# A change to a kernel

A Trainium2 kernel in raw Bass. Each change is traced through the code before it is run; then its result is given, and at the end why.

## The inputs

From the reference program:

~~~python
D_MODEL = 1024
BATCH = 1
SEQ = 1024
DEPTH = 1
N_MLSTM_HEADS = 4
MLSTM_WIDTH = D_MODEL // 2
V_HEAD_DIM = MLSTM_WIDTH // N_MLSTM_HEADS
QK_HEAD_DIM = V_HEAD_DIM // 2
QK_WIDTH = N_MLSTM_HEADS * QK_HEAD_DIM
N_GATES = 4 * N_MLSTM_HEADS
CHUNK = 128
N_FOURIER_GROUPS = 4
FOURIER_WIDTH = D_MODEL - MLSTM_WIDTH
FOURIER_GROUP_DIM = FOURIER_WIDTH // N_FOURIER_GROUPS
MIX_WIDTH = MLSTM_WIDTH + FOURIER_WIDTH
IN_SPLITS = [QK_WIDTH, QK_WIDTH, MLSTM_WIDTH, MLSTM_WIDTH, FOURIER_WIDTH, N_GATES]
IN_COLS = sum(IN_SPLITS)
D_FF = 4 * D_MODEL
N_MOD = 6
ALPHA = (2 * DEPTH) ** 0.25
BETA = (8 * DEPTH) ** -0.25
LN_EPS = 1e-5
_first_inputs = first_inputs
_narrow_inputs = first_inputs
DEPTH_2 = 2
N_HEADS = 8
QK_NOPE = 128
QK_ROPE = 64
V_HEAD = 128
Q_LORA = 384
KV_LORA = 256
ATTN_WIDTH = N_HEADS * V_HEAD
ROPE_THETA = 10000.0
Q_BLOCK = 128
CONV_WIDTH = D_MODEL
CONV_K = 31
RMS_EPS = 1e-6
N_MIXERS = 2
N_MLA = (DEPTH_2 + 1) // 2
N_CONV = DEPTH_2 // 2
HEAD_DIM = 64
def setup_inputs(seed=0):
    out = dict(first_inputs(seed))
    for name, value in second_inputs(seed + 1).items():
        if name != "x":
            out[name + "_2"] = value
    for name, value in third_inputs(seed + 2).items():
        if name != "x":
            out[name + "_3"] = value
    return out
def setup_inputs(seed=0):
    import zlib
    import numpy as np
    out = dict(_drawn_inputs(seed))
    spreads = {}
    factors = {}
    for name, (base, spread) in spreads.items():
        noise = np.random.default_rng([zlib.crc32(name.encode()), seed]).standard_normal(out[name].shape)
        drawn = base * np.exp(spread * noise) if base else spread * noise
        out[name] = __import__('jax').numpy.asarray(drawn.astype(out[name].dtype))
    for name, factor in factors.items():
        out[name] = (out[name] * factor).astype(out[name].dtype)
    return out
~~~

## The kernel

This version passes the check below. Parts that the changes do not touch are left out, as marked.

~~~python
from contextlib import ExitStack
import concourse.bass as bass
from concourse import mybir
F32 = mybir.dt.float32
I32 = mybir.dt.int32
ALU = mybir.AluOpType
ACT = mybir.ActivationFunctionType
AX = mybir.AxisListType
P = 128
SEQ = 1024
D = 1024
NT = SEQ // P
DT = D // P
# ... lines 14 to 19 left out
    def __init__(self, sem, names, rounds=1, base=0):
        self.sem, self.names, self.rounds, self.turn, self.base = sem, names.split(), rounds, 0, base
    def did(self, name):
        assert self.names[self.turn % len(self.names)] == name, (name, self.names, self.turn)
        self.turn += 1
        return self.sem, 1
    def after(self, i, name):
        return self.sem, self.base + i * len(self.names) + (self.names.index(name) + 1)
# ... lines 28 to 43 left out
ALPHA_1 = 2.0 ** 0.25
# ... lines 45 to 59 left out
def build(nc, io, out):
    with ExitStack() as ctx:
        def sb(name, shape, dt=F32):
            return ctx.enter_context(nc.sbuf_tensor(name, shape, dt))
        def sem(name):
            return ctx.enter_context(nc.semaphore(name))
        X = sb("X", [P, DT, SEQ])
        H = sb("H", [P, DT, SEQ])
        ABC = sb("ABC", [P, 3 * DT, SEQ])
        A, B, C = ABC[:, 0:DT, :], ABC[:, DT:2 * DT, :], ABC[:, 2 * DT:3 * DT, :]
        Af, Bf, Cf, Hf = (t[:, :, :].rearrange("p m t -> p (m t)") for t in (A, B, C, H))
        ring = sb("ring", [P, RING, SLOT])
        params = sb("params", [P, N_PARAMS])
        kept = sb("kept", [P, 2048])
        ident = sb("ident", [P, P])
# ... lines 75 to 81 left out
        bank = ctx.enter_context(nc.psum_tensor("bank", [P, 8, HALF], F32))
# ... lines 83 to 90 left out
        x_landed = [sem(f"x_landed{m}") for m in range(DT)]
        ones_ready = sem("ones_ready")
        out_written = [sem(f"out_written{n}") for n in range(2)]
        def steps(tag, names, rounds=1):
            return Steps(sem(tag), names, rounds)
# ... lines 96 to 148 left out
        def norm_steps(slot, kind, names):
            if (slot, kind) not in norm_kinds:
                norm_kinds[slot, kind] = [sem(f"norm{slot}_{kind}"), 0]
# ... lines 152 to 155 left out
        class Norm:
# ... lines 157 to 183 left out
            def col(self, what, j):
                return norm_cols[:, self.slot % 2, 16 * j + 4 * what:16 * j + 4 * what + 4]
# ... lines 186 to 222 left out
        def norm_std(act, N, j, eps):
# ... lines 224 to 232 left out
            nc.scalar.activation(N.col(3, j), src, ACT.Sqrt, bias=eps, scale=float(DT) / N.n).then_inc(*N.std.did(f"{j}"))
        def norm_rstd(v, N, j):
            if N.centred:
# ... lines 236 to 239 left out
                nc.vector.tensor_tensor(N.col(2, j), N.col(1, j), N.col(1, j), ALU.mult).then_inc(*N.small.did(f"msq{j}"))
                v.wait_ge(*N.small.after(0, f"msq{j}"))
                nc.vector.tensor_tensor(N.col(2, j), N.col(0, j), N.col(2, j), ALU.subtract).then_inc(*N.small.did(f"var{j}"))
                v.wait_ge(*N.small.after(0, f"var{j}"))
                nc.vector.tensor_scalar(N.col(2, j), N.col(2, j), 0.0, None, ALU.max).then_inc(*N.small.did(f"floor{j}"))
            if N.twin:
                v.wait_ge(*N.stat.after(0, f"{j}"))
                nc.vector.tensor_copy(N.col(1, j), bank[:, N.banks[0] + j, 0:4]).then_inc(*N.small.did(f"moved{j}"))
                v.wait_ge(*N.small.after(0, f"moved{j}"))
                v.wait_ge(*N.twin.small.after(0, f"rstd{j}"))
                nc.vector.tensor_tensor(N.col(2, j), N.col(1, j), N.twin.col(0, j), ALU.mult).then_inc(*N.small.did(f"once{j}"))
                v.wait_ge(*N.small.after(0, f"once{j}"))
                nc.vector.tensor_tensor(N.col(2, j), N.col(2, j), N.twin.col(0, j), ALU.mult).then_inc(*N.small.did(f"twice{j}"))
            v.wait_ge(*N.std.after(0, f"{j}"))
            nc.vector.reciprocal(N.col(0, j), N.col(3, j)).then_inc(*N.small.did(f"rstd{j}"))
            if N.twin:
                v.wait_ge(*N.small.after(0, f"rstd{j}"))
                nc.vector.tensor_tensor(N.col(0, j), N.col(0, j), N.twin.col(0, j), ALU.mult).then_inc(*N.small.did(f"both{j}"))
# ... lines 258 to 281 left out
        def norm_affine(act, N, j, k, dst, gain, bias, func=ACT.Identity):
            act.wait_ge(*N.out.after(0, f"o{j}_{k}"))
            nc.scalar.activation(dst, dst, func, scale=gain, bias=bias).then_inc(*N.done.did(f"{j}_{k}"))
# ... lines 285 to 294 left out
        def chain_std(act, N, j, eps):
            act.wait_ge(*N.stat.after(0, f"{j}"))
            row = norm_sums[:, 0, j, :]
            if N.centred:
# ... lines 299 to 301 left out
                nc.scalar.activation(row, row, ACT.Sqrt, bias=eps).then_inc(*N.std.did(f"{j}"))
            else:
                nc.scalar.activation(row, bank[:, 2 * j, :], ACT.Sqrt, bias=eps).then_inc(*N.std.did(f"{j}"))
# ... lines 305 to 314 left out
        def in_sequence(kind, names, rounds=1):
            if kind not in sequences:
                sequences[kind] = [sem(kind), 0]
# ... lines 318 to 321 left out
        class Seven:
# ... lines 323 to 334 left out
            def weights(self, j, which, part):
# ... lines 336 to 338 left out
            def did(self, what, j):
                return self.dve.did(f"{what}_{j}")
            def after(self, j, what):
                return self.dve.after(0, f"{what}_{j}")
# ... lines 343 to 360 left out
        def seven_product(S, j, slot, lhs, rhs, start=True):
# ... lines 362 to 365 left out
        def seven_products(pe, S, j, rhs, free, ready={}, beside=None):
# ... lines 367 to 376 left out
            seven_product(S, j, 0, S.weights(j, 0, 0), b11).then_inc(products_done, 1)
            before("p2")
            seven_product(S, j, 1, S.weights(j, 0, 1), b21).then_inc(products_done, 1)
# ... lines 380 to 395 left out
            seven_product(S, j, 4, S.weights(j, 1, 1), t4, start=False).then_inc(products_done, 1)
# ... lines 397 to 403 left out
        if 1 in BLOCKS:
            c_row = C[:, 7, :]
            c_landed = sem("c_landed")
            ada_landed = [sem(f"ada_landed{n}") for n in range(4)]
# ... lines 408 to 425 left out
            gates_landed = sem("gates_landed")
            fourier_landed = sem("fourier_landed")
            gate_products = steps("gate_products", "both")
            folds = steps("folds", " ".join(f"even{g} odd{g}" for g in range(4)))
# ... lines 430 to 434 left out
            rows_act = steps("rows_scalar", "i z abs exp ln r_wi r_wk r_em r_dec")
            rows_dve = steps("rows_vector", "reset1 reset2 logf zero cumf cumb mf mb ends1 ends2 prev r c wi last wk dec cols decay")
            rows_pe = steps("rows_tensor", "c wk em decay")
            lstm_landed = sem("lstm_landed")
            cell_zero = steps("cell_zero", "zeroed")
            CELLS = 2 * NT
# ... lines 441 to 450 stand in the diff
            head_dve = steps("heads_vector", " ".join(f"stats{c} aggr{c}" for c in ripe[:6]) + " rstd_early "
                             + "sum0 stats0 aggr0 sum7 stats7 aggr7 rstd_late norm0 " + " ".join(f"gate{c}" for c in gate_order[:4])
                             + " norm7 " + " ".join(f"gate{c}" for c in gate_order[4:]))
            head_act = steps("heads_scalar", "std_early norm3 norm2 norm4 norm5 std_late norm1 norm6")
            head_pe = steps("heads_tensor", " ".join(f"turn{c}" for c in gate_order))
            head_cols_ready = steps("heads_recip", "r_early r_late")
            scaled_x = steps("scaled_x", "x1")
            x_again = sem("x_again")
# ... lines 459 to 464 left out
            first_squared = sem("first_squared")
            hid = A
# ... lines 467 to 476 left out
            gate_w = Cf[:, 0:SEQ].rearrange("p (k n) -> p k n", k=DT)
            chan_dft = kept[:, 0:2 * P]
            spectra = Hf[:, 0:4 * SEQ].rearrange("p (s g n) -> p s g n", s=4, g=4)
            folded = norm_sums.rearrange("p w j t -> p (w j) t")
            folded_in = [kept[:, 2 * P + g * HALF:2 * P + (g + 1) * HALF] if g < 2 else folded[:, g, :] for g in range(4)]
# ... lines 482 to 484 left out
            R = 64
            RC = 36
            row = lambda k: Cf[0:R, k * SEQ:(k + 1) * SEQ]
            r_i, r_z, r_t, r_f, r_b, r_c, r_r, r_wi = (row(k) for k in range(8))
            r_m, r_wk, r_em = r_z, r_i, r_f
# ... lines 490 to 495 stand in the diff
            decays = small[:, 48:80].rearrange("p (n c) -> p n c", n=4)
            recips = small[:, 80:96].rearrange("p (k h) -> p k h", k=4)
            at = 0
            def carve(n, shape=None, **kw):
# ... lines 500 to 512 stand in the diff
            head_stats = head_cols[:, 0:48].rearrange("p (b h k) -> p b h k", b=2, h=4)
            at_ripe = {c: n for n, c in enumerate(ripe)}
            head_mv = head_cols[:, 64:128].rearrange("p (n h k) -> p n h k", n=NT, h=4)
            head_std = head_cols[:, 128:160].rearrange("p (n h) -> p n h", n=NT)
# ... lines 517 to 522 stand in the diff
                return i, d, c, slice(c * P, (c + 1) * P)
        def chain_tensor(pe, name, N1, N2):
            def sums(j, *tiles_):
                for k in tiles_:
                    chain_sum(pe, N2, j, k, half_of(C, k, j), half_of(X, k, j))
            pe.wait_ge(*taken(name))
            sums(0, 0, 1, 2)
            norm_stat(pe, N1, 1)
            sums(0, 3, 4)
            norm_spread(pe, N1, 1)
            sums(0, 5, 6, 7)
            sums(1, *range(DT))
        def chain_scalar(act, name, N1, N2, eps1, eps2, gain, bias, summed, gain2=None, bias2=None):
            def affine(j, *tiles_):
                for k in tiles_:
                    norm_affine(act, N1, j, k, half_of(X, k, j), gain(k), bias(k))
# ... lines 539 to 611 left out
        def b1_gpsimd(pool):
# ... lines 613 to 638 left out
            nc.gpsimd.tensor_tensor(quarter(H, 0, 1), quarter(H, 0, 1), quarter(H, 0, 0), ALU.subtract).then_inc(*rhs_proj.did("t1"))
            for j in range(1, 7):
                seven_lhs(pool, S, j, "s1", "s2", "s3", "s4")
            pool.wait_ge(*S.done(6, 4))
            pool.dma_start(X[:, :, :], io["x"]).then_inc(x_again, 16)
            pool.wait_ge(*channel_dft.all())
            pool.dma_start(kept[:, 0:14 * P], io["lstm_const"]).then_inc(lstm_landed, 16)
# ... lines 646 to 654 stand in the diff
            pool.wait_ge(x_again, 16)
            def head_sums_of(i):
# ... lines 657 to 676 stand in the diff
            pool.wait_ge(*residual_ready.after(0, "sum"))
            nc.gpsimd.tensor_tensor(t3_up, quarter(H, 1, 1), quarter(H, 0, 1), ALU.subtract).then_inc(*rhs_up.did("t3"))
            pool.wait_ge(*rhs_up.after(0, "t3"))
            nc.gpsimd.tensor_tensor(t2_up, t3_up, quarter(H, 0, 0), ALU.add).then_inc(*rhs_up.did("t2"))
# ... lines 681 to 686 left out
            def hidden_sums(g, q):
                low, high = (lambda h: half_of(hid, q, h)), (lambda h: half_of(hid, q + 4, h))
# ... lines 689 to 693 left out
                nc.gpsimd.tensor_tensor(t3_down[:, q], high(1), low(1), ALU.subtract).then_inc(*rhs_down.did("t3"))
                pool.wait_ge(*rhs_down.after(i, "t3"))
                nc.gpsimd.tensor_tensor(t2_down[:, q], t3_down[:, q], low(0), ALU.add).then_inc(*rhs_down.did("t2"))
                nc.gpsimd.tensor_tensor(low(1), low(1), low(0), ALU.subtract).then_inc(*rhs_down.did("t1"))
# ... lines 698 to 700 left out
                nc.gpsimd.tensor_tensor(t4_down[:, q], high(0), t2_down[:, q], ALU.subtract).then_inc(*rhs_down.did("t4"))
# ... lines 702 to 707 left out
        def b1_tensor(pe):
# ... lines 709 to 772 left out
            pe.wait_ge(*rows_act.after(0, "r_em"))
# ... lines 774 to 782 left out
            for g in range(4):
# ... lines 784 to 786 left out
                for s in range(4):
# ... lines 788 to 790 left out
                    nc.tensor.matmul(odd, spectra[:, s, g, P:2 * P], ring[:, (t0 + s) % RING, HALF:2 * HALF],
                                     start=(s == 0), stop=(s == 3), skip_group_check=True)
                for s in range(4):
                    mm = nc.tensor.matmul(odd[:, 0:1], spectra[:, s, g, 0:P], par("alternate"), start=False, stop=(s == 3),
                                          skip_group_check=True)
                if g == 3:
                    mm.then_inc(products_done, 8)
                else:
                    mm.then_inc(*position_dft.did(f"g{g}"))
            pe.wait_ge(lstm_landed, 16)
            pe.wait_ge(*rows_act.all())
            for n in range(4):
                mm = nc.tensor.matmul(bank[:, 7, n * NT:(n + 1) * NT], sel_pair[:, n, :], ends[:, 3, :],
                                      start=True, stop=True)
            mm.then_inc(*rows_pe.did("decay"))
            pe.wait_ge(*taken("dft"))
            pe.wait_ge(*rows_dve.all())
            pe.wait_ge(*cell_zero.all())
# ... lines 809 to 820 stand in the diff
                    mm = nc.tensor.matmul(bank[:, 1, q * P:(q + 1) * P], sel_pair[:, 2 * d + q, :], r_wi[:, now], start=True, stop=True)
                mm.then_inc(*cell_pe.did(f"bcast{n}"))
# ... lines 823 to 835 stand in the diff
                    mm = nc.tensor.transpose(bank[:, 1, 256 + q * P:256 + (q + 1) * P], A[:, 2 + q, now], ident[:, :])
                mm.then_inc(*cell_pe.did(f"keys{n}"))
            def cell_back(n):
                i, d, c, now = cell_of(n)
                pe.wait_ge(*cell_dve.after(0, f"probs{n}"))
                if n:
# ... lines 842 to 858 stand in the diff
                    cell_front(n + 1)
                if n >= 0:
                    cell_back(n)
            def head_turn(c):
# ... lines 863 to 865 left out
                for h in range(4):
                    mm = nc.tensor.transpose(bank[:, turn_bank[c], h * P:(h + 1) * P], sums[:, 0, c, h * P:(h + 1) * P], ident[:, :])
                mm.then_inc(*head_pe.did(f"turn{c}"))
            def first_pair(h, src, first):
                for m in range(2):
                    s = START["mix"][0] + m
                    landed(pe, s, s)
                    for k in range(first, first + 4):
                        mm = nc.tensor.matmul(bank[:, 2 * m + h, :], ring[:, s % RING, k * P:(k + 1) * P], half_of(src, k, h),
                                              start=(k == 4), stop=(k == 3), skip_group_check=True)
                    if first == 0:
                        mm.then_inc(products_done, 1)
            pe.wait_ge(*cell_act.after(0, f"keys{CELLS - 1}"))
            pe.wait_ge(*cell_dve.after(0, f"probs{CELLS - 1}"))
            first_pair(0, B, 4)
            pe.wait_ge(*cell_act.all())
            pe.wait_ge(*cell_dve.all())
# ... lines 883 to 916 left out
        def b1_scalar(act):
# ... lines 918 to 937 left out
            nc.scalar.activation(r_i, gate_rows(0), ACT.Identity, bias=par("b_gate")[0:R]).then_inc(*rows_act.did("i"))
            nc.scalar.activation(r_z, gate_rows(R), ACT.Identity, bias=par("b_gate")[R:2 * R]).then_inc(*rows_act.did("z"))
# ... lines 940 to 944 left out
            for j in range(7):
# ... lines 946 to 951 left out
                if j == 3:
                    act.wait_ge(*ada_dve.all())
                    act.wait_ge(*rows_act.after(0, "z"))
                    nc.scalar.activation(r_t, r_z, ACT.Abs).then_inc(*rows_act.did("abs"))
                    act.wait_ge(*rows_act.after(0, "abs"))
                    nc.scalar.activation(r_t, r_t, ACT.Exp, scale=-1.0).then_inc(*rows_act.did("exp"))
                    act.wait_ge(*rows_act.after(0, "exp"))
                    nc.scalar.activation(r_t, r_t, ACT.Ln, bias=1.0).then_inc(*rows_act.did("ln"))
            act.wait_ge(*rows_dve.after(0, "wi"))
            nc.scalar.activation(r_wi, r_wi, ACT.Exp).then_inc(*rows_act.did("r_wi"))
            act.wait_ge(*rows_dve.after(0, "wk"))
            nc.scalar.activation(r_wk, r_wk, ACT.Exp).then_inc(*rows_act.did("r_wk"))
            nc.scalar.activation(r_em, r_m, ACT.Exp, scale=-1.0).then_inc(*rows_act.did("r_em"))
            act.wait_ge(*rows_dve.after(0, "dec"))
            nc.scalar.activation(ends[:, 3, :], ends[:, 3, :], ACT.Exp).then_inc(*rows_act.did("r_dec"))
            for s in (2, 3):
                for b, half in enumerate(("low", "high")):
# ... lines 969 to 976 left out
            def head_norm(c):
                n = at_ripe[c]
                for h in range(4):
                    last = nc.scalar.activation(sums[:, 0, c, h * P:(h + 1) * P], sums[:, 0, c, h * P:(h + 1) * P], ACT.Identity,
                                                scale=head_rstd[:, n, h:h + 1], bias=head_bias[:, n, h:h + 1])
                last.then_inc(*head_act.did(f"norm{c}"))
            for n in range(-1, CELLS):
# ... lines 984 to 1006 stand in the diff
            nc.scalar.activation(head_std[:, 0:4], head_mv[:, 0:4, :, 1], ACT.Sqrt, bias=eps_ln).then_inc(*head_act.did("std_early"))
            act.wait_ge(*head_dve.after(0, "rstd_early"))
            for c in (3, 2, 4, 5):
                head_norm(c)
            act.wait_ge(*head_dve.after(0, "aggr7"))
            nc.scalar.activation(head_std[:, 4:8], head_mv[:, 4:8, :, 1], ACT.Sqrt, bias=eps_ln).then_inc(*head_act.did("std_late"))
# ... lines 1013 to 1017 left out
            take(act, "up0", lambda ps, m, h: nc.scalar.activation(
                half_of(hid, 4 * m, h), ps, ACT.Relu, bias=par("b_ff1", 4 * m)), 0, 2)
            for j, (name, q) in enumerate(ff_pairs):
# ... lines 1021 to 1026 left out
        def b1_vector(v):
# ... lines 1028 to 1063 left out
            def rows_reset():
                v.wait_ge(*ada_dve.all())
                nc.vector.memset(r_r, 1.0).then_inc(*rows_dve.did("reset1"))
# ... lines 1067 to 1069 left out
            def rows_log():
                v.wait_ge(*rows_act.after(0, "ln"))
# ... lines 1072 to 1084 left out
            def rows_ends():
                v.wait_ge(*rows_dve.after(0, "mb"))
                for rows, last_at in ((slice(0, 4), P - 1), (slice(32, 36), 0)):
                    nc.vector.tensor_copy(ends[rows, 0, :], chunked(r_b)[rows, :, last_at])
                    nc.vector.tensor_copy(ends[rows, 1, :], chunked(r_m)[rows, :, last_at]).then_inc(
                        *rows_dve.did("ends1" if last_at else "ends2"))
                nc.vector.tensor_copy(ends[0:4, 2, 1:NT], chunked(r_m)[0:4, 0:NT - 1, P - 1])
                nc.vector.tensor_copy(ends[32:36, 2, 0:NT - 1], chunked(r_m)[32:36, 1:NT, 0]).then_inc(*rows_dve.did("prev"))
                v.wait_ge(*rows_dve.after(0, "prev"))
            def rows_steps():
                nc.vector.tensor_tensor(r_r, r_b, r_m, ALU.subtract).then_inc(*rows_dve.did("r"))
                nc.vector.tensor_tensor(r_c, r_i, r_b, ALU.subtract).then_inc(*rows_dve.did("c"))
                v.wait_ge(*rows_dve.after(0, "c"))
            def rows_weights():
                nc.vector.tensor_tensor(chunked(r_wi), chunked(r_r), per_chunk(2), ALU.add).then_inc(*rows_dve.did("wi"))
                nc.vector.tensor_tensor(ends[:, 4, :], ends[:, 0, :], ends[:, 1, :], ALU.subtract).then_inc(*rows_dve.did("last"))
                v.wait_ge(*rows_dve.after(0, "last"))
                nc.vector.tensor_tensor(chunked(r_wk), chunked(r_c), per_chunk(4), ALU.add).then_inc(*rows_dve.did("wk"))
                nc.vector.tensor_tensor(ends[:, 3, :], ends[:, 4, :], ends[:, 2, :], ALU.add).then_inc(*rows_dve.did("dec"))
# ... lines 1104 to 1193 left out
            nc.vector.tensor_copy(decays, bank[:, 7, 0:4 * NT]).then_inc(*rows_dve.did("decay"))
            v.wait_ge(*cell_zero.all())
            v.wait_ge(*taken("dft"))
            def head_stat(c):
# ... lines 1198 to 1200 left out
                for h in range(4):
                    last = nc.vector.bn_stats(head_stats[:, n % 2, h, :], sums[:, 0, c, h * P:(h + 1) * P])
# ... lines 1203 to 1211 left out
                nc.vector.scalar_tensor_tensor(head_bias[:, first:last], head_mv[:, first:last, :, 0], -1.0, head_rstd[:, first:last],
                                               ALU.mult, ALU.mult).then_inc(*head_dve.did(f"rstd_{name}"))
            for n in range(-1, CELLS):
                if n + 1 < CELLS:
# ... lines 1216 to 1238 stand in the diff
                    nc.vector.tensor_tensor(recips[:, 1, :], recips[:, 0, :], floor, ALU.max).then_inc(*cell_dve.did(f"guard{n}"))
                    v.wait_ge(*cell_dve.after(0, f"guard{n}"))
                    nc.vector.tensor_tensor(two(2), den, two(1), ALU.max).then_inc(*cell_dve.did(f"den{n}"))
# ... lines 1242 to 1251 stand in the diff
                        head_stat(ready)
            head_recip("early", 0, 4, "std_early")
            v.wait_ge(*cell_act.all())
            for c in ripe[6:]:
                nc.vector.tensor_tensor(sums[:, 0, c, :], sums[:, 0, c, :], sums[:, 1, c, :], ALU.add).then_inc(*head_dve.did(f"sum{c}"))
# ... lines 1257 to 1259 left out
            def head_norm(c):
                n = at_ripe[c]
                v.wait_ge(*head_dve.after(0, "rstd_late"))
                for h in range(4):
                    part = sums[:, 0, c, h * P:(h + 1) * P]
# ... lines 1265 to 1278 left out
            v.wait_ge(*scaled_x.after(0, "x1"))
# ... lines 1280 to 1335 left out
        if 2 in BLOCKS:
# ... lines 1337 to 1342 left out
            mla_landed = sem("mla_landed")
            x_middle = nc.dram_tensor("x_middle", (P, DT, SEQ), F32, kind="Internal").ap()
            middle_kept, middle_back = sem("middle_kept"), sem("middle_back")
# ... lines 1346 to 1383 left out
            q_swapped = sem("q_swapped")
# ... lines 1385 to 1428 left out
        def b2_gpsimd(pool):
            pool.wait_ge(*rms_mla.stat.all())
            pool.dma_start(kept[:, 0:9 * P], io["mla_const"]).then_inc(mla_landed, 16)
# ... lines 1432 to 1480 left out
        def b2_tensor(pe):
# ... lines 1482 to 1552 left out
            def scores(hd, n):
# ... lines 1554 to 1557 left out
                for m in (n, n + 1):
# ... lines 1559 to 1562 left out
                    for a in range(0, width, HALF):
                        z = min(width, a + HALF)
                        nc.tensor.matmul(score_bank(m)[:, a:z], q_n[:, b * P:(b + 1) * P], k_n[:, a:z], start=True, stop=False,
                                         skip_group_check=True)
# ... lines 1567 to 1570 left out
                low, high, short = parts
# ... lines 1572 to 1595 left out
            def out_turned(hd, n):
# ... lines 1597 to 1599 left out
                nc.tensor.transpose(bank[:, 7, 0:P], o_tok[:, n % 2, :], ident[:, :]).then_inc(*mla_pe.did(f"ot{n}_{hd}"))
# ... lines 1601 to 1651 left out
        def b2_scalar(act):
# ... lines 1653 to 1687 left out
            def weights(hd, n):
# ... lines 1689 to 1733 left out
            def scaled(c):
                act.wait_ge(*conv_u_ready.after(c, "u1"))
                for k in range(SHARED):
                    if k == 0:
                        nc.scalar.activation(C[:, c, :], conv_us[c % 4][:, 0:SEQ], ACT.Identity, scale=conv_tap(c, 0),
                                             bias=par("conv_dw_b", c)).then_inc(*conv_scaled.did("tap0"))
# ... lines 1740 to 1781 left out
        def b2_vector(v):
# ... lines 1783 to 1849 left out
            def masked(hd, n):
# ... lines 1851 to 1965 left out
        if 3 in BLOCKS:
# ... lines 1967 to 2061 left out
            x_lev, state, u_ = [None] + slots[19:24], slots[24], slots[25]
# ... lines 2063 to 2230 left out
        def b3_tensor(pe):
# ... lines 2232 to 2275 left out
            def scores(n, i):
# ... lines 2277 to 2551 left out
            for m, h in order(0, 2):
# ... lines 2553 to 2555 left out
                for k in range(DT):
# ... lines 2557 to 2562 left out
                    mm = nc.tensor.matmul(bank[:, 2 * m + h, :], ring[:, s % RING, k * P:(k + 1) * P],
                                          H[:, k, h * HALF:(h + 1) * HALF], start=(k == 0), stop=(k == DT - 1),
                                          skip_group_check=True)
# ... lines 2566 to 2578 left out
            def down_rest(j, b, m, h, start=False, stop=False):
                for n in range(6):
# ... lines 2581 to 2583 left out
                    mm = nc.tensor.matmul(bank[:, down_bank[b], :], ring[:, down_tile(j, m, part) % RING, k * P:(k + 1) * P],
                                          half_of(ABC, 11 * part + k, h), start=start and n == 0, stop=stop and n == 5,
                                          skip_group_check=True)
# ... lines 2587 to 2625 left out
        def b3_scalar(act):
# ... lines 2627 to 2646 left out
            def out_kept(n):
                pair, b = UNITS[n]
                now = slice(b * P, (b + 1) * P)
# ... lines 2650 to 2654 left out
            def weights(n):
# ... lines 2656 to 2810 left out
        def b3_vector(v):
# ... lines 2812 to 2819 left out
            def masked(n, i):
# ... lines 2821 to 2897 left out
            def rk(m):
# ... lines 2899 to 2901 left out
                else:
                    v.wait_ge(*prep_pe.after(0, "sums"))
                nc.vector.tensor_tensor(rk_[:, m % 2, :], r_[:, m, :], k_[:, m, :], ALU.mult).then_inc(*prep_dve.did(f"rk{m}"))
            def queries(m):
# ... lines 2906 to 2935 left out
            for n, h in order(4, 14):
# ... lines 2937 to 2941 left out
                if (n, h) == (7, 1):
                    for j in range(2):
                        v.wait_ge(*prep_act.after(0, f"norm{j}"))
                        nc.vector.tensor_scalar(rows_norm[j], rows_norm[j], 1e-12, None, ALU.max).then_inc(*prep_dve.did(f"guard{j}"))
                        own(f"guard{j}")
                        nc.vector.reciprocal(rows_norm[j], rows_norm[j]).then_inc(*prep_dve.did(f"recip{j}"))
                    v.wait_ge(*prep_act.after(0, "to"))
                    nc.vector.tensor_copy(decay_last, decay_to[:, :, L - 1::L]).then_inc(*prep_dve.did("last"))
# ... lines 2950 to 2982 left out
            for i in range(-2, NCH):
# ... lines 2984 to 2986 left out
                if 0 <= c < NCH - 1:
                    v.wait_ge(*rw_pe.after(0, f"state{c}"))
                    nc.vector.tensor_tensor(state, state, bank_q(6), ALU.add).then_inc(*rw_dve.did(f"sum{c}"))
                    v.wait_ge(*rw_dve.after(0, f"sum{c}"))
                    nc.vector.tensor_tensor(state, state, decay_last[:, :, c:c + 1].broadcast_to([P, 4, L]),
                                            ALU.mult).then_inc(*rw_dve.did(f"state{c}"))
                if 0 <= c1 < NCH:
                    level(4, c1)
                if c2 < NCH:
                    v.wait_ge(*rw_pe.after(0, f"gram{c2}"))
                    v.wait_ge(*rw_act.after(0, f"ident{c2}"))
# ... lines 2998 to 3003 left out
                    nc.vector.tensor_tensor(t_r[c2 % 3].rearrange("p q (b t) -> p q b t", b=2), r_rows,
                                            causal_r.unsqueeze(1).unsqueeze(1).broadcast_to([P, 4, 2, L]), ALU.mult).then_inc(*rw_dve.did(f"t_r{c2}"))
# ... lines 3006 to 3015 left out
            for h in range(2):
                part = slice(h * HALF, (h + 1) * HALF)
                v.wait_ge(*lnx_act.after(0, f"std{h}"))
                nc.vector.reciprocal(rows_recip[:, part], rows_std[:, part]).then_inc(*lnx_dve.did(f"recip{h}"))
# ... lines 3020 to 3082 left out
            for j in range(4):
# ... lines 3084 to 3086 left out
                now = lambda name: down_dve.after(j, name)
# ... lines 3088 to 3093 left out
                v.wait_ge(*now("c11_v"))
# ... lines 3095 to 3098 left out
                v.wait_ge(*now("c11_v"))
                add("v", part, part, from_bank("p6"))
                v.wait_ge(*now("v"))
# ... lines 3102 to 3104 left out
                v.wait_ge(*now("w"))
                add("c22_w", rows(1, 1), rows(1, 1), whole)
                v.wait_ge(*down_pe.after(j, "p7"))
                v.wait_ge(*now("c22_w"))
# ... lines 3109 to 3111 left out
                v.wait_ge(*now("c12_w"))
# ... lines 3113 to 3129 left out
        def _(pool):
            pool.dma_start(params[:, :], io["params"]).then_inc(params_landed, 16)
            pool.dma_start(ident[:, :], io["ident"]).then_inc(params_landed, 16)
# ... lines 3133 to 3174 left out
def _host_arrays(i):
# ... lines 3176 to 3181 left out
    if 1 in BLOCKS:
# ... lines 3183 to 3205 left out
        arrays["chan_dft"] = (np.concatenate([np.cos(turn(P, P)), np.sin(turn(P, P))], 1) * scale).astype(np.float32)
        pos = np.stack([np.cos(turn(SEQ, SEQ)), -np.sin(turn(SEQ, SEQ))])[:, 0:HALF, 0:HALF].reshape(2, 4, P, HALF)
        arrays["dft"] = pos.transpose(1, 2, 0, 3).reshape(4, P, 2 * HALF).astype(np.float32)
        parts["alternate"] = (1.0 - 2.0 * (np.arange(P) % 2)).astype(np.float32)[:, None]
        const = np.zeros((P, 14, P), np.float32)
        for d in range(2):
            for h in range(4):
                const[32 * d + h, 4 * d + h, :] = 1.0
                e = 64 * (h % 2)
                const[32 * d + h, 8 + 2 * d + h // 2, e:e + 64] = 1.0
        s, t = np.meshgrid(np.arange(P), np.arange(P), indexing="ij")
        const[:, 12] = np.where(s <= t, 0.0, -1e30)
        const[:, 13] = np.where(s >= t, 0.0, -1e30)
        arrays["lstm_const"] = const.reshape(P, 14 * P)
    if 2 in BLOCKS:
        g = lambda name: f(name + "_2")
        w_in = g("mla_w_in")[0]
# ... lines 3223 to 3243 left out
        const = np.zeros((P, 9, P), np.float32)
# ... lines 3245 to 3251 left out
    if 3 in BLOCKS:
# ... lines 3253 to 3287 left out
        bias = np.where(count > 0, np.log(np.maximum(count, 1)), -1e30)[None] - slopes[:, None, None] * far * (count > 0)
# ... lines 3289 to 3313 left out
~~~

## The check

Each version is built for the chip and then run in the instruction-level simulator with its race detector on. The run must end, and the outputs must be finite and agree with the reference within bounds. A version can fail by a data race, a semaphore race, a deadlock, NaN or inf, wrong values, a read of memory that it has not written, or a refusal by the build. The simulator fills memory that was never written with NaN and refuses most reads of bytes that still belong to an earlier tile.

## Change 1, to the kernel above

~~~diff
--- before.py
+++ after.py
@@ -441,10 +441,9 @@
             def in_turn(first, second):
                 return " ".join(" ".join([f"{what}{n + 1}" for what in first if n + 1 < CELLS] + [f"{what}{n}" for what in second if n >= 0])
                                 for n in range(-1, CELLS))
-            cell_pool = steps("cell_gpsimd", " ".join(f"low{n} high{n}" for n in range(CELLS)))
             cell_pe = steps("cell_tensor", in_turn(("bcast", "values", "scores", "keys"), ("out", "state")))
             cell_act = steps("cell_scalar", in_turn(("weights", "keys"), ("out",)))
-            cell_dve = steps("cell_vector", in_turn(("queries", "values", "probs"), ("neg", "guard", "den", "recip", "state")))
+            cell_dve = steps("cell_vector", in_turn(("masked", "queries", "values", "probs"), ("neg", "guard", "den", "recip", "state")))
             ripe = [4, 3, 5, 2, 6, 1, 0, 7]
             gate_order = [3, 2, 1, 0, 4, 5, 6, 7]
             head_pool = steps("heads_gpsimd", " ".join(f"sum{c}" for c in ripe[:6]))
@@ -490,6 +489,7 @@
             chunked = lambda r: r.rearrange("p (c s) -> p c s", s=P)
             sel_head = kept[0:R, 0:8 * P].rearrange("p (n q) -> p n q", n=8)
             sel_pair = kept[0:R, 8 * P:12 * P].rearrange("p (n q) -> p n q", n=4)
+            half_rows = lambda h: slice(64 * (h % 2), 64 * (h % 2) + 64)
             causal = kept[:, 12 * P:14 * P].rearrange("p (d q) -> p d q", d=2)
             token_cols = cols[:, 0:3 * NT * RC].rearrange("p (k c r) -> p k c r", k=3, c=NT)
             ends = small[0:R, 8:48].rearrange("p (k c) -> p k c", k=5)
@@ -500,13 +500,12 @@
                 nonlocal at
                 at += n
                 return Cf[:, at - n:at].rearrange(shape, **kw) if shape else Cf[:, at - n:at]
-            keys_bd = carve(1024, "p (d h s) -> p d h s", d=2, h=4)
-            weights_t = carve(512)
+            weights_t = [carve(512) for _ in range(2)]
             probs_t = [norm_room[:, 512 * n:512 * n + 512] for n in range(2)]
             values = [carve(516, "p (h v) -> p h v", h=4) for _ in range(2)]
             queries = [carve(256, "p (q t) -> p q t", q=2) for _ in range(2)]
-            keys_tok = [carve(512, "p (h k) -> p h k", h=4) for _ in range(2)]
-            cell = carve(1032, "p (d h v) -> p d h v", d=2, h=4)
+            keys_tok = [carve(256, "p (h k) -> p h k", h=4) for _ in range(2)]
+            cell = carve(516, "p (d q v) -> p d q v", d=2, q=2)
             assert at <= 5632
             sums = Hf.rearrange("p (d c n) -> p d c n", d=2, c=NT)
             head_cols = Cf[:, 5632:6144]
@@ -517,6 +516,7 @@
             head_rstd = head_cols[:, 160:192].rearrange("p (n h) -> p n h", n=NT)
             head_bias = head_cols[:, 192:224].rearrange("p (n h) -> p n h", n=NT)
             turn_bank = {3: 4, 2: 5, 1: 6, 0: 7, 4: 4, 5: 5, 6: 6, 7: 7}
+            by_side = lambda t: t.rearrange("p (q e t) -> p e q t", q=2, e=2)
             def cell_of(n):
                 i, d = n // 2, n % 2
                 c = i if d == 0 else NT - 1 - i
@@ -646,9 +646,7 @@
             pool.wait_ge(*rows_pe.after(0, "em"))
             pool.wait_ge(*rows_act.after(0, "r_em"))
             pool.wait_ge(*rows_dve.after(0, "dec"))
-            pool.memset(keys_bd, 0.0)
             for n in range(2):
-                pool.memset(keys_tok[n], 0.0)
                 pool.memset(values[n], 1.0)
             pool.memset(cell, 0.0).then_inc(*cell_zero.did("zeroed"))
             pool.wait_ge(*cell_zero.all())
@@ -657,20 +655,11 @@
                 for c in ripe[2 * (i - 5):2 * (i - 5) + 2]:
                     pool.wait_ge(*cell_act.after(0, f"out{2 * i + 1}"))
                     nc.gpsimd.tensor_tensor(sums[:, 0, c, :], sums[:, 0, c, :], sums[:, 1, c, :], ALU.add).then_inc(*head_pool.did(f"sum{c}"))
-            for n in range(CELLS):
-                i, d, c, now = cell_of(n)
-                if n >= 2:
-                    pool.wait_ge(*cell_pe.after(0, f"scores{n - 2}"))
-                for e, name in enumerate(("low", "high")):
-                    rows = slice(64 * e, 64 * e + 64)
-                    nc.gpsimd.tensor_copy(keys_bd[rows, d, e::2, :], A[rows, 2:4, now]).then_inc(*cell_pool.did(f"{name}{n}"))
-                    pool.wait_ge(*cell_pool.after(0, f"{name}{n}"))
-                if 1 <= n <= DT:
-                    last = nc.gpsimd.tensor_scalar(X[:, n - 1, :], X[:, n - 1, :], ALPHA_1, None, ALU.mult)
-                    if n == DT:
-                        last.then_inc(*scaled_x.did("x1"))
-                if n in (13, 15):
-                    head_sums_of(n // 2 - 1)
+            for m in range(DT):
+                last = nc.gpsimd.tensor_scalar(X[:, m, :], X[:, m, :], ALPHA_1, None, ALU.mult)
+            last.then_inc(*scaled_x.did("x1"))
+            for i in (5, 6):
+                head_sums_of(i)
             head_sums_of(7)
             S = seven_ff
             pool.wait_ge(*ln_ff.all())
@@ -809,12 +798,10 @@
             def cell_front(n):
                 i, d, c, now = cell_of(n)
                 if n:
-                    pe.wait_ge(*cell_act.after(0, f"weights{n - 1}"))
-                nc.tensor.matmul(bank[:, 0, :], ident[:, :], causal[:, d:d + 1, :].broadcast_to([P, 4, P]),
-                                 start=True, stop=False, skip_group_check=True)
+                    pe.wait_ge(*cell_dve.after(0, f"masked{n - 1}"))
                 for h in range(4):
                     nc.tensor.matmul(bank[:, 0, h * P:(h + 1) * P], sel_head[:, 4 * d + h, :], r_r[:, now],
-                                     start=False, stop=True, skip_group_check=True)
+                                     start=True, stop=True)
                 if n:
                     pe.wait_ge(*cell_act.after(0, f"keys{n - 1}"))
                 for q in range(2):
@@ -823,13 +810,14 @@
                 if n:
                     pe.wait_ge(*cell_dve.after(0, f"values{n - 1}"))
                 for h in range(4):
-                    mm = nc.tensor.transpose(bank[:, 2, h * P:(h + 1) * P], A[:, 4 + h, now], ident[:, :])
+                    mm = nc.tensor.transpose(bank[:, 7, h * P:(h + 1) * P], A[:, 4 + h, now], ident[:, :])
                 mm.then_inc(*cell_pe.did(f"values{n}"))
-                pe.wait_ge(*cell_pool.after(0, f"high{n}"))
                 if n:
                     pe.wait_ge(*cell_dve.after(0, f"probs{n - 1}"))
                 for h in range(4):
-                    mm = nc.tensor.matmul(bank[:, 3, h * P:(h + 1) * P], keys_bd[:, d, h, :], A[:, h // 2, now], start=True, stop=True)
+                    rows = half_rows(h)
+                    mm = nc.tensor.matmul(bank[:, 2 + h % 2, h // 2 * P:(h // 2 + 1) * P], A[rows, 2 + h // 2, now], A[rows, h // 2, now],
+                                          start=True, stop=True, skip_group_check=True)
                 mm.then_inc(*cell_pe.did(f"scores{n}"))
                 pe.wait_ge(*cell_dve.after(0, f"queries{n}"))
                 for q in range(2):
@@ -842,17 +830,21 @@
                     pe.wait_ge(*cell_act.after(0, f"out{n - 1}"))
                 if n >= 2:
                     pe.wait_ge(*cell_dve.after(0, f"state{n - 2}"))
+                num = lambda h: bank[:, 4 + h % 2, (h // 2) * 129:(h // 2) * 129 + 129]
                 for h in range(4):
-                    num = bank[:, 4 + h // 2, (h % 2) * 129:(h % 2) * 129 + 129]
-                    nc.tensor.matmul(num, probs_t[n % 2][:, h * P:(h + 1) * P], values[n % 2][:, h, :], start=True, stop=False)
-                    mm = nc.tensor.matmul(num, queries[n % 2][:, h // 2, :], cell[:, d, h, :], start=False, stop=True)
+                    nc.tensor.matmul(num(h), probs_t[n % 2][:, h * P:(h + 1) * P], values[n % 2][:, h, :],
+                                     start=(h < 2), stop=False, skip_group_check=True)
+                for h in range(4):
+                    rows = half_rows(h)
+                    mm = nc.tensor.matmul(num(h), queries[n % 2][rows, h // 2, :], cell[rows, d, h // 2, :],
+                                          start=False, stop=True, skip_group_check=True)
                 mm.then_inc(*cell_pe.did(f"out{n}"))
                 pe.wait_ge(*cell_act.after(0, f"keys{n}"))
                 if n:
                     pe.wait_ge(*cell_dve.after(0, f"state{n - 1}"))
                 for h in range(4):
-                    mm = nc.tensor.matmul(bank[:, 6 + h // 2, (h % 2) * 129:(h % 2) * 129 + 129],
-                                          keys_tok[n % 2][:, h, :], values[n % 2][:, h, :], start=True, stop=True)
+                    mm = nc.tensor.matmul(bank[half_rows(h), 6, (h // 2) * 129:(h // 2) * 129 + 129],
+                                          keys_tok[n % 2][:, h, :], values[n % 2][:, h, :], start=True, stop=True, skip_group_check=True)
                 mm.then_inc(*cell_pe.did(f"state{n}"))
             for n in range(-1, CELLS):
                 if n + 1 < CELLS:
@@ -984,23 +976,21 @@
                 if n + 1 < CELLS:
                     i, d, c, now = cell_of(n + 1)
                     col = lambda k, h: token_cols[:, k, c, 32 * d + h:32 * d + h + 1]
-                    act.wait_ge(*cell_pe.after(0, f"bcast{n + 1}"))
-                    if n >= 0:
-                        act.wait_ge(*cell_dve.after(0, f"probs{n}"))
+                    act.wait_ge(*cell_dve.after(0, f"masked{n + 1}"))
+                    rows = weights_t[(n + 1) % 2]
                     for h in range(4):
-                        last = nc.scalar.activation(weights_t[:, h * P:(h + 1) * P], bank[:, 0, h * P:(h + 1) * P], ACT.Exp, bias=col(0, h))
+                        last = nc.scalar.activation(rows[:, h * P:(h + 1) * P], rows[:, h * P:(h + 1) * P], ACT.Exp, bias=col(0, h))
                     last.then_inc(*cell_act.did(f"weights{n + 1}"))
                     act.wait_ge(*cell_pe.after(0, f"keys{n + 1}"))
                     for h in range(4):
-                        e = 64 * (h % 2)
-                        last = nc.scalar.activation(keys_tok[(n + 1) % 2][:, h, e:e + 64], bank[:, 1, 256 + h * 64:256 + h * 64 + 64],
+                        last = nc.scalar.activation(keys_tok[(n + 1) % 2][:, h, :], bank[:, 1, 256 + h * 64:256 + h * 64 + 64],
                                                     ACT.Identity, scale=col(1, h))
                     last.then_inc(*cell_act.did(f"keys{n + 1}"))
                 if n >= 0:
                     i, d, c, now = cell_of(n)
                     act.wait_ge(*cell_dve.after(0, f"recip{n}"))
                     for h in range(4):
-                        last = nc.scalar.activation(sums[:, d, c, h * P:(h + 1) * P], bank[:, 4 + h // 2, (h % 2) * 129:(h % 2) * 129 + P],
+                        last = nc.scalar.activation(sums[:, d, c, h * P:(h + 1) * P], bank[:, 4 + h % 2, (h // 2) * 129:(h // 2) * 129 + P],
                                                     ACT.Identity, scale=recips[:, 3, h:h + 1])
                     last.then_inc(*cell_act.did(f"out{n}"))
             act.wait_ge(*head_dve.after(0, f"aggr{ripe[3]}"))
@@ -1216,23 +1206,26 @@
                     m = n + 1
                     i, d, c, now = cell_of(m)
                     v.wait_ge(*cell_pe.after(0, f"bcast{m}"))
+                    nc.vector.tensor_tensor(weights_t[m % 2].rearrange("p (h t) -> p h t", h=4), bank[:, 0, :].rearrange("p (h t) -> p h t", h=4),
+                                            causal[:, d:d + 1, :].broadcast_to([P, 4, P]), ALU.add).then_inc(*cell_dve.did(f"masked{m}"))
                     nc.vector.tensor_tensor(queries[m % 2], A[:, 0:2, now], bank[:, 1, 0:256].rearrange("p (q t) -> p q t", q=2),
                                             ALU.mult).then_inc(*cell_dve.did(f"queries{m}"))
                     v.wait_ge(*cell_pe.after(0, f"values{m}"))
                     if m >= 2:
                         v.wait_ge(*cell_pe.after(0, f"state{m - 2}"))
-                    nc.vector.tensor_copy(values[m % 2][:, :, 0:P], bank[:, 2, :].rearrange("p (h v) -> p h v", h=4)
+                    nc.vector.tensor_copy(values[m % 2][:, :, 0:P], bank[:, 7, :].rearrange("p (h v) -> p h v", h=4)
                                           ).then_inc(*cell_dve.did(f"values{m}"))
                     v.wait_ge(*cell_pe.after(0, f"scores{m}"))
                     v.wait_ge(*cell_act.after(0, f"weights{m}"))
-                    nc.vector.tensor_tensor(probs_t[m % 2], bank[:, 3, :], weights_t, ALU.mult).then_inc(*cell_dve.did(f"probs{m}"))
+                    nc.vector.tensor_tensor(by_side(probs_t[m % 2]), bank[:, 2:4, 0:256].rearrange("p e (q t) -> p e q t", q=2),
+                                            by_side(weights_t[m % 2]), ALU.mult).then_inc(*cell_dve.did(f"probs{m}"))
                 if n >= 0:
                     i, d, c, now = cell_of(n)
                     v.wait_ge(*cell_pe.after(0, f"out{n}"))
                     if n:
                         v.wait_ge(*cell_act.after(0, f"out{n - 1}"))
-                    den = bank[:, 4:6, 0:258].rearrange("p b (h v) -> p b h v", h=2)[:, :, :, P]
-                    two = lambda k: recips[:, k, :].rearrange("p (b h) -> p b h", b=2)
+                    den = bank[:, 4:6, 0:258].rearrange("p e (q v) -> p e q v", q=2)[:, :, :, P]
+                    two = lambda k: recips[:, k, :].rearrange("p (q e) -> p e q", e=2)
                     floor = token_cols[:, 2, c, 32 * d:32 * d + 4]
                     nc.vector.tensor_scalar(two(0), den, -1.0, None, ALU.mult).then_inc(*cell_dve.did(f"neg{n}"))
                     v.wait_ge(*cell_dve.after(0, f"neg{n}"))
@@ -1242,10 +1235,10 @@
                     v.wait_ge(*cell_dve.after(0, f"den{n}"))
                     nc.vector.reciprocal(recips[:, 3, :], recips[:, 2, :]).then_inc(*cell_dve.did(f"recip{n}"))
                     v.wait_ge(*cell_pe.after(0, f"state{n}"))
-                    for h in range(4):
+                    for q in range(2):
                         last = nc.vector.scalar_tensor_tensor(
-                            cell[:, d, h, :], cell[:, d, h, :], decays[:, 2 * d + h // 2, c:c + 1],
-                            bank[:, 6 + h // 2, (h % 2) * 129:(h % 2) * 129 + 129], ALU.mult, ALU.add)
+                            cell[:, d, q, :], cell[:, d, q, :], decays[:, 2 * d + q, c:c + 1],
+                            bank[:, 6, q * 129:q * 129 + 129], ALU.mult, ALU.add)
                     last.then_inc(*cell_dve.did(f"state{n}"))
                     for ready in {12: ripe[0:2], 14: ripe[2:4], 15: ripe[4:6]}.get(n, ()):
                         v.wait_ge(*head_pool.after(0, f"sum{ready}"))
~~~

### Trace

1. The hunks in order.
 - Steps lists: `cell_pool` is dropped, and `cell_dve` gains `masked{n}` ahead of `queries{n}`.
 - Views: `half_rows(h)` gives partitions 0-63 or 64-127; `by_side` splits 512 columns as (q e t).
 - Carving of `Cf`: `keys_bd` goes, `weights_t` becomes two buffers of 512, `keys_tok` shrinks to 256 each, `cell` to 516.
 - Pool: two kinds of memset go, the key copies go, and X is scaled in one run of eight.
 - PE: bank 0 loses the mask matmul, values move from bank 2 to bank 7, scores use banks 2 and 3 by head parity with K=64, numerators use banks 4 and 5 by parity, states use bank 6 by partition half.
 - ACT: Exp runs in place on SBUF, `keys_tok` is dense, the output bank is `4 + h % 2`.
 - DVE: new mask add, values from bank 7, probs over banks 2-3, den re-indexed, two state updates instead of four.

2. Turn counts. For m, DVE issues `masked`, `queries`, `values`, `probs`, then for n `neg`, `guard`, `den`, `recip`, `state`. That is the order in `in_turn`. At n=-1 only the first four run; at n=15 only the last five. The assert in `did` holds. PE and ACT names keep their order.

3. Carving. `weights_t` takes 0-1024, `values` 1024-2056, `queries` 2056-2568, `keys_tok` 2568-3080, `cell` 3080-3596, below 5632. These columns held gate rows in partitions 0-63: `r_wk` at 0, `r_m` at 1024, `r_t` at 2048, `r_em` at 3072. Could a new writer land on a row still being read? Pool waits for `rows_pe` "em", `rows_act` "r_em" and `rows_dve` "dec" before the memsets. The PE turns order c, wk, em, so `r_wk` has been read by then. DVE waits `cell_zero.all()` before its first `masked0`; ACT writes `weights_t[0]` after `masked0` and `keys_tok[0]` after PE `keys0`, which follows DVE `queries0`. All three writers come after the memsets. The live rows `r_r` (6144) and `r_wi` (7168) lie above the carved part.

4. Removed memsets. `keys_tok` is now written in full: four heads of 64 columns on 128 partitions. The ones column of `values` and all of `cell` are still memset. `weights_t[m % 2]` is filled whole by `masked{m}` before Exp reads it. No byte is read before a write.

5. Bank 0. Four matmuls with K=64 each have `start=True, stop=True` on separate 128-column ranges. A later start clears written-bits of the bank, but not data, and nothing accumulates there afterwards. `masked{m}` waits for `bcast{m}`, whose increment sits on a later matmul; the Trainium skill on TensorE says that matmuls complete in program order, so bank 0 is finished. PE rewrites it after `cell_dve.after(0, f"masked{n - 1}")`. ACT no longer reads bank 0. The mask is added as fp32, -1e30 in masked places, giving Exp of zero as before.

6. Double-buffered `weights_t`. Does `masked2` overwrite `weights_t[0]` before `probs0` has read it? `probs0` is awaited by PE in `cell_front(1)`, and `bcast2` is issued after that; `masked2` waits for `bcast2`. ACT's `weights0` was awaited by `probs0`. The same chain serves m=8 and m=15.

7. Bank 7 for values. It held the decay products: columns 0-31, read by `nc.vector.tensor_copy(decays, bank[:, 7, 0:4 * NT])` with "decay", the last name of `rows_dve`. PE waits `rows_dve.all()` before the cells. Later writes wait for `values{n - 1}`. States no longer go there. `turn_bank` puts chunks 0 and 7 in bank 7, but norm0 and norm7 need sums finished after `cell_act.all()`, long after `values15`. The waits in `head_turn` are left out, yet the data dependence is printed.

8. Scores. For h=0..3 the banks are 2, 3, 2, 3 and the rows 0-63, 64-127, 0-63, 64-127. Stationary and moving operands start at the same partition, which is legal at 0 and 64. The PSUM page of the Trainium skill warns that two row tiles must not write one bank at once; each bank here gets one row tile only. Neighbours with K=128 (transposes before and after) occupy all row groups and write banks 7 and 1. Removing the wait on `cell_pool` removes only the dependence on `keys_bd`; A itself is unchanged. Rewriting waits for `probs{n - 1}`.

9. Probs. Input `bank[:, 2:4, 0:256]` is (e, q, t) and `by_side` puts element (e, q, t) at column (2q+e)·128+t, that is head h. One PSUM input, one SBUF input, three free dimensions: legal. All 256 columns of each bank are written. Then `first_pair(0, B, 4)` takes banks 0 and 2 after `probs15`, which follows `masked15` and is itself the reader of bank 2. Banks 1 and 3 come after `cell_dve.all()`.

10. Numerators. Heads 0 and 1 start banks 4 and 5; heads 2 and 3 write columns 129-257 with `start=False`. Would they add to old values? The start of head 0 cleared the bits of the whole of bank 4, and head 1's those of bank 5, so heads 2 and 3 overwrite. No later start disturbs either bank before the second loop, which adds K=64 products on top. Row tile 0 writes only bank 4 and row tile 64 only bank 5. `queries[rows]` and `cell[rows, d, h // 2]` hold the same head half. PE rewrites the banks after ACT `out{n - 1}`, which follows DVE's reads through `recip{n - 1}`.

11. State. Output partitions follow head parity, width 64 matches `keys_tok[:, h, :]`, columns 0-128 or 129-257. Head 2's start clears bits only, leaving head 0's data. Different column tiles may share a bank on disjoint partitions. DVE updates `cell[:, d, q, :]` with `decays[:, 2 * d + q, c:c + 1]`; the constant `const[32 * d + h, 8 + 2 * d + h // 2, e:e + 64]` gives each half its own head. PE waits `state{n - 1}` before bank 6 is reused and `state{n - 2}` before reading `cell`, and `state{n}` on DVE follows `out{n}` on PE.

12. Denominators and outputs. `den` is (e, q), `two` maps "(q e)" to (e, q), so recips column h is head h, matching `floor` and ACT's `recips[:, 3, h:h + 1]`. ACT reads `4 + h % 2`, `(h // 2) * 129`, the layout PE wrote.

13. Pool. The eight X scalings follow the wait on `x_again`; one increment sits on the last. Each core takes instructions in order and completion needs all cores, so it covers the earlier seven. Could `head_sums_of(5)` block? It waits `out11`; DVE at n=12 waits for its sums, after `recip11` was issued in the trip before, and ACT's `out11` needs `masked12`, also issued at n=11. For i=6, `out13` against n=14 is alike; for i=7, `out15` needs `recip15`, issued before the wait in trip 15. No cycle forms.

14. Forecast: no fault is found. The riskiest new access is the `start=False` write of heads 2 and 3 into banks 4 and 5; `start=(h < 2)` on the first loop closes it. Row tiles sharing a bank are closed by `2 + h % 2` and `4 + h % 2`. The version should pass.

Verdict before the run: it passes the check (chance of passing: 90 in 100).

### Result

The version passed the check. It also gave the right result on a Trainium2 chip.

## Why change 1 passed

A near version failed with a data race:

~~~text
PsumBankConflict: PSUM bank conflict (core 0): PE WRITE(bank) and the earlier PE WRITE(bank) both use PSUM bank 0, partitions 0-31, and nothing orders them: the earlier instruction is PE instruction #421 and engine PE is only synchronized with PE instructions through #420. PSUM collision: two Tensor Engine matmuls from different row tiles (stationary operands at SBUF partitions 0 and 64, tiling mode 32x128) write the same PSUM bank quadrant (partitions 0-127 and 0-127) without ordering. The PE array runs different row tiles of one tiling mode concurrently; on trn2 this is NRT error 1004 (PSUM_COLLISION) at 4 or more fp32 columns per matmul and silently wrong sums at 1-2 columns.
[cut]
~~~

From that version to this one (the hunks that bear on the fault; 9 others are left out):

~~~diff
--- before.py
+++ after.py
@@ -489,8 +488,6 @@
             r_m, r_wk, r_em = r_z, r_i, r_f
             chunked = lambda r: r.rearrange("p (c s) -> p c s", s=P)
-            sel_head = kept[:, 0:8 * P].rearrange("p (n q) -> p n q", n=8)
-            sel_pair = kept[:, 8 * P:12 * P].rearrange("p (n q) -> p n q", n=4)
-            gates_twice = Cf[:, 6 * SEQ:8 * SEQ].rearrange("p (k t) -> p k t", k=2)
-            quarter_rows = lambda d, e: slice(64 * e + 32 * d, 64 * e + 32 * d + 32)
+            sel_head = kept[0:R, 0:8 * P].rearrange("p (n q) -> p n q", n=8)
+            sel_pair = kept[0:R, 8 * P:12 * P].rearrange("p (n q) -> p n q", n=4)
             half_rows = lambda h: slice(64 * (h % 2), 64 * (h % 2) + 64)
             causal = kept[:, 12 * P:14 * P].rearrange("p (d q) -> p d q", d=2)
@@ -806,18 +801,15 @@
                     pe.wait_ge(*cell_dve.after(0, f"masked{n - 1}"))
                 for h in range(4):
-                    rows = quarter_rows(d, h % 2)
-                    nc.tensor.matmul(bank[:, 0, h * P:(h + 1) * P], sel_head[rows, 4 * d + h, :], gates_twice[rows, 0, now],
-                                     start=True, stop=True, skip_group_check=True)
+                    nc.tensor.matmul(bank[:, 0, h * P:(h + 1) * P], sel_head[:, 4 * d + h, :], r_r[:, now],
+                                     start=True, stop=True)
                 if n:
                     pe.wait_ge(*cell_act.after(0, f"keys{n - 1}"))
                 for q in range(2):
-                    rows = quarter_rows(d, q)
-                    mm = nc.tensor.matmul(bank[:, 1, q * P:(q + 1) * P], sel_pair[rows, 2 * d + q, :], gates_twice[rows, 1, now],
-                                          start=True, stop=True, skip_group_check=True)
+                    mm = nc.tensor.matmul(bank[:, 1, q * P:(q + 1) * P], sel_pair[:, 2 * d + q, :], r_wi[:, now], start=True, stop=True)
                 mm.then_inc(*cell_pe.did(f"bcast{n}"))
                 if n:
                     pe.wait_ge(*cell_dve.after(0, f"values{n - 1}"))
                 for h in range(4):
-                    mm = nc.tensor.transpose(bank[:, 2, h * P:(h + 1) * P], A[:, 4 + h, now], ident[:, :])
+                    mm = nc.tensor.transpose(bank[:, 7, h * P:(h + 1) * P], A[:, 4 + h, now], ident[:, :])
                 mm.then_inc(*cell_pe.did(f"values{n}"))
                 if n:
@@ -825,5 +817,5 @@
                 for h in range(4):
                     rows = half_rows(h)
-                    mm = nc.tensor.matmul(bank[:, 3, h * P:(h + 1) * P], A[rows, 2 + h // 2, now], A[rows, h // 2, now],
+                    mm = nc.tensor.matmul(bank[:, 2 + h % 2, h // 2 * P:(h // 2 + 1) * P], A[rows, 2 + h // 2, now], A[rows, h // 2, now],
                                           start=True, stop=True, skip_group_check=True)
                 mm.then_inc(*cell_pe.did(f"scores{n}"))
@@ -839,8 +831,8 @@
                 if n >= 2:
                     pe.wait_ge(*cell_dve.after(0, f"state{n - 2}"))
-                num = lambda h: bank[:, 4 + h // 2, (h % 2) * 129:(h % 2) * 129 + 129]
+                num = lambda h: bank[:, 4 + h % 2, (h // 2) * 129:(h // 2) * 129 + 129]
                 for h in range(4):
                     nc.tensor.matmul(num(h), probs_t[n % 2][:, h * P:(h + 1) * P], values[n % 2][:, h, :],
-                                     start=(h % 2 == 0), stop=False, skip_group_check=True)
+                                     start=(h < 2), stop=False, skip_group_check=True)
                 for h in range(4):
                     rows = half_rows(h)
~~~

This version holds because, in the cell code, every loop of PE matmuls that starts at different SBUF partitions keeps each start in its own PSUM bank. The riskiest split is the K=64 one: `rows = half_rows(h)` starts odd heads at partition 64. Scores go to `bank[:, 2 + h % 2, ...]` and numerators to `bank[:, 4 + h % 2, ...]`, so heads 0 and 2 share a bank, and heads 1 and 3 share the other. The broadcasts use `kept[0:R, ...]` with `r_r[:, now]`, so all four writes to bank 0 start at partition 0.

The near version took `quarter_rows(d, h % 2)`. Its heads 0 and 1 started at partitions 0 and 64 for d=0, and both wrote bank 0. That is the message's pair: mode 32x128, partitions 0 and 64, bank 0. Its scores, all in `bank[:, 3, ...]`, and numerators, in `4 + h // 2`, mixed both halves of the rows too; the message as printed names only bank 0, so a failure there is likely but not shown.

The deciding rule is stated by the message and by the Trainium skill's PSUM page: TensorE writes from different row tiles of one tiling mode must not meet in one bank and quadrant, and queue order alone does not prevent it.

The trace in hindsight. The forecast was right. Steps 8 and 10 decided it, with "each bank here gets one row tile only" and the parity split of banks 4 and 5. Step 5 is false in "nothing accumulates there afterwards": `first_pair(0, B, 4)` later accumulates k=4 to 7 in bank 0. It is harmless, since `start=(k == 4)` opens the group. Step 5 also left the start partition of the bank 0 matmuls unexamined, which is where the near version failed; `kept[0:R, ...]` closes it. Step 7's end rests on the left-out waits of `head_turn`, and step 9's "Banks 1 and 3" on left-out later lines. The pass settles both in the simulator, and the right result on the chip agrees.

To carry over. When a change slices matmul operands at different SBUF start partitions, list for each group of matmuls the start partition and the PSUM bank, and check that no two starts of one tiling mode write the same bank and quadrant without ordering.
